# A change to a kernel

A Trainium2 kernel in Tile for eight cores. Each change is traced through the code before it is run; then its result is given, and at the end why.

## The inputs

From the reference program:

~~~python
D_MODEL = 1024
BATCH = 1
SEQ = 128
DEPTH = 1
DEC_BATCH = 1
DEC_SEQ = 512
PAST_LEN = 256
GRID_W = 64
ATT_WIDTH = D_MODEL // 2
CONV_WIDTH = D_MODEL - ATT_WIDTH
HEAD_DIM = 64
N_ATT_HEADS = ATT_WIDTH // HEAD_DIM
CONV_K = 3
WIN_ROWS_MAX = 8
WIN_COLS = 16
COL_BLOCK = 16
KEY_SPAN = COL_BLOCK + WIN_COLS
N_COL_BLOCKS = GRID_W // COL_BLOCK
CTX_Q_BLOCK = 128
N_GROUPS = 4
EXPERTS_PER_GROUP = 4
N_EXPERTS = N_GROUPS * EXPERTS_PER_GROUP
TOP_K = 2
D_EXPERT = D_MODEL // 4
ALPHA = (2 * DEPTH) ** 0.25
BETA = (8 * DEPTH) ** -0.25
LN_EPS = 1e-5
NEG_INF = -1e30
kernel_name = "hybrid_natten_shortconv_hmoe_diffusion_step"
_drawn_inputs = setup_float32
def setup_float32(seed: int = 0) -> dict:
    key = jax.random.key(0)
    ks = jax.random.split(key, 22)
    D = D_MODEL
    mix = ATT_WIDTH + CONV_WIDTH
    def nrm(k, shape, s):
        return s * jax.random.normal(k, shape, jnp.float32)
    return {
        "x_prompt": nrm(ks[0], (BATCH, SEQ, D), 1.0),
        "x_sample": nrm(ks[1], (DEC_BATCH, DEC_SEQ, D), 1.0),
        "cache_k": nrm(ks[2], (DEC_BATCH, DEPTH, N_ATT_HEADS, PAST_LEN, HEAD_DIM), 1.0),
        "cache_v": nrm(ks[3], (DEC_BATCH, DEPTH, N_ATT_HEADS, PAST_LEN, HEAD_DIM), 1.0),
        "c": nrm(ks[4], (DEC_BATCH, D), 1.0),
        "c_ctx": nrm(ks[5], (D,), 1.0),
        "w_ada": nrm(ks[6], (DEPTH, D, 6 * D), 0.5 * D ** -0.5),
        "b_ada": nrm(ks[7], (DEPTH, 6 * D), 0.02),
        "w_in": nrm(ks[8], (DEPTH, D, 3 * ATT_WIDTH + 3 * CONV_WIDTH), D ** -0.5),
        "conv_w": nrm(ks[9], (DEPTH, CONV_K, CONV_WIDTH), CONV_K ** -0.5),
        "rpb": nrm(ks[10], (DEPTH, N_ATT_HEADS, 2 * WIN_ROWS_MAX - 1, 2 * WIN_COLS - 1), 0.1),
        "w_out": nrm(ks[11], (DEPTH, mix, D), BETA * mix ** -0.5),
        "ln1_g": 1.0 + nrm(ks[12], (DEPTH, D), 0.02),
        "ln1_b": nrm(ks[13], (DEPTH, D), 0.02),
        "w_router_group": nrm(ks[14], (DEPTH, D, N_GROUPS), D ** -0.5),
        "b_router_group": nrm(ks[15], (DEPTH, N_GROUPS), 0.01),
        "w_router_expert": nrm(ks[16], (DEPTH, D, N_EXPERTS), D ** -0.5),
        "b_router_expert": nrm(ks[17], (DEPTH, N_EXPERTS), 0.01),
        "w_expert_in": nrm(ks[18], (DEPTH, N_EXPERTS, D, 2 * D_EXPERT), D ** -0.5),
        "w_expert_out": nrm(ks[19], (DEPTH, N_EXPERTS, D_EXPERT, D), BETA * D_EXPERT ** -0.5),
        "ln2_g": 1.0 + nrm(ks[20], (DEPTH, D), 0.02),
        "ln2_b": nrm(ks[21], (DEPTH, D), 0.02),
    }
def setup_float32(seed=0):
    import zlib
    import numpy as np
    out = dict(_drawn_inputs(seed))
    spreads = {}
    factors = {'cache_k': 8.0,
     'cache_v': 6.845,
     'rpb': 64.0,
     'ln1_g': 2.789,
     'b_router_group': 159.06,
     'b_router_expert': 45.259,
     'ln2_g': 25.804,
     'ln2_b': 23.994,
     'ln1_b': 3.844}
    for name, (base, spread) in spreads.items():
        noise = np.random.default_rng([zlib.crc32(name.encode()), seed]).standard_normal(out[name].shape)
        drawn = base * np.exp(spread * noise) if base else spread * noise
        out[name] = __import__('jax').numpy.asarray(drawn.astype(out[name].dtype))
    for name, factor in factors.items():
        out[name] = (out[name] * factor).astype(out[name].dtype)
    return out
def setup_inputs():
    return {k: jnp.asarray(v).astype(jnp.bfloat16) for k, v in setup_float32(0).items()}
~~~

## The kernel

This version passes the check below. Lines that stand in the diff are not repeated here, as marked.

~~~python
import numpy as np
import ml_dtypes
from concourse import mybir
import concourse.bass as bass
# ... lines 5 to 10 stand in the diff
GROUPS = [list(range(8))]
# ... lines 12 to 18 stand in the diff
        "cache_k": (None, None, C, None, None),
        "cache_v": (None, None, C, None, None),
        "c": (None, C),
        "c_ctx": (C,),
        "w_ada": (None, C, None),
        "conv_w": (None, None, C),
        "rpb": (None, C, None, None),
        "w_expert_in": (None, C, None, None),
        "w_expert_out": (None, C, None, None),
    }
def _consts():
    eye = np.eye(128, dtype=np.float32)
    rev = eye[::-1].copy()
    mask = np.zeros((128, 4, 32), np.float32)
    for p in range(128):
        q = 127 - p
        c = q % 16
        for n in range(4):
            qc = 16 * n + c
            cs = min(max(qc - 8, 0), 48)
            kc = KS[n] + np.arange(32)
            bad = ~((kc >= cs) & (kc < cs + 16))
            mask[p, n] = np.where(bad, -1e30, 0.0)
    return np.concatenate([eye, rev, mask.reshape(128, 128)], axis=1).astype(ml_dtypes.bfloat16)
def kernel(tc, ins, outs):
    nc = tc.nc
    import contextlib
    with contextlib.ExitStack() as st:
        pool = st.enter_context(tc.sbuf_pool(name="sbuf", bufs=1))
        wk = st.enter_context(tc.sbuf_pool(name="wk", bufs=2))
        pp = st.enter_context(tc.psum_pool(name="ps", bufs=8))
        dp = st.enter_context(tc.tile_pool(name="dram", bufs=1, space=bass.MemoryType.DRAM))
        _body(tc, nc, ins, outs, pool, wk, pp, dp)
# ... lines 52 to 71 stand in the diff
    S.dma_start(out=xin[:, 0], in_=ins["x_prompt"][0])
    S.dma_start(out=cst[:], in_=ctab[:])
    eye = cst[:, 0:128]
# ... lines 75 to 97 stand in the diff
    def after(dma, inst, why):
# ... lines 99 to 145 stand in the diff
                o = 2 * ((j - j0) * 8 + k)
                T.matmul(m[:, o:o + 2], lhsT=wada[:, j * 1024 + k:(j + 1) * 1024:8], rhs=scnd[:], start=True, stop=True)
        w = j1 - j0
# ... lines 149 to 161 stand in the diff
    for i in range(5):
        t = ps([128, 8, 128], BF)
# ... lines 164 to 178 stand in the diff
    vT = pool.tile([64, 640], BF, name="vT")
    vB = pool.tile([64, 4, 8, 32], BF, name="vB")
# ... lines 181 to 186 stand in the diff
    dg = pool.tile([64, 3, 128], BF, name="dg")
    P.tensor_copy(cwf[:], cw[:])
# ... lines 189 to 232 stand in the diff
            T.matmul(sp[:, 0:256], lhsT=rev, rhs=bm[:, n], start=True, stop=False)
            T.matmul(sp[:, 0:256], lhsT=q, rhs=klat[:, :, KS[n]:KS[n] + 32], start=False, stop=True)
            T.matmul(sp[:, 256:512], lhsT=q, rhs=ckT[:], start=True, stop=True)
        else:
            T.matmul(sp[:, 0:128], lhsT=qP[:], rhs=kT[:, 0:128], start=True, stop=True)
# ... lines 238 to 257 stand in the diff
    for n in range(4):
        for hw in range(2):
            T.transpose(t[:, 2 * n + hw], vB[:, n, 4 * hw:4 * hw + 4].rearrange("d w k -> d (w k)"), eye[0:64, 0:64])
    T.transpose(t[:, 8], vT[:, 0:128], eye[0:64, 0:64])
    V.tensor_copy(vt[:], t[:])
    for c0, ncol in ((0, 128), (129, 256), (385, 256)):
        cp = ps([128, 256])
        for i in range(3):
            T.matmul(cp[:, 0:ncol], lhsT=dg[:, i], rhs=yp[:, c0 + i:c0 + i + ncol], start=i == 0, stop=i == 2)
        if c0 == 0:
            V.tensor_tensor(mixL[H, :, 0:16], cp[H, 0:128].rearrange("p (s i) -> p s i", s=8),
                            bgT[H, 0:128].rearrange("p (s i) -> p s i", s=8), op=ALU.mult)
        else:
# ... lines 271 to 285 stand in the diff
            T.matmul(o[:], lhsT=vv, rhs=pt[n][:, a], start=a == 0, stop=a == len(vs) - 1)
        if n < 4:
# ... lines 288 to 381 stand in the diff
    V.tensor_scalar_mul(ngm, gm, -1.0)
    ge = pool.tile([80, 4], F32, name="ge")
    A.activation(ge[:], L[:, 0:4], AF.Exp, bias=ngm, accum_out=gs)
    oh = pool.tile([80, 4], F32, name="oh")
    V.tensor_scalar(oh[:], L[:, 0:4], gm, None, op0=ALU.is_ge)
    el = pool.tile([80, 4, 4], F32, name="el")
    V.tensor_tensor(el[:], L[:, 4:20].rearrange("t (g e) -> t g e", g=4), oh[:].unsqueeze(2).broadcast_to((80, 4, 4)), op=ALU.mult)
    e4 = pool.tile([80, 4], F32, name="e4")
    V.tensor_reduce(e4[:], el[:].rearrange("t g e -> t e g"), axis=AX.X, op=ALU.add)
    V.tensor_reduce(em, e4[:], axis=AX.X, op=ALU.max)
    V.tensor_scalar_mul(nem, em, -1.0)
    ex = pool.tile([80, 4], F32, name="ex")
    A.activation(ex[:], e4[:], AF.Exp, bias=nem)
    msk = pool.tile([80, 4], F32, name="msk")
    V.tensor_scalar(msk[:], e4[:], em, -1e30, op0=ALU.is_ge, op1=ALU.mult)
    V.tensor_tensor(msk[:], msk[:], e4[:], op=ALU.add)
    V.tensor_reduce(m2, msk[:], axis=AX.X, op=ALU.max)
    V.tensor_scalar(msk[:], e4[:], m2, None, op0=ALU.is_ge)
    V.tensor_tensor(ex[:], ex[:], msk[:], op=ALU.mult)
    V.tensor_reduce(ssum, ex[:], axis=AX.X, op=ALU.add)
    V.tensor_tensor(ssum, ssum, gs, op=ALU.mult)
    V.reciprocal(ssum, ssum)
    V.tensor_scalar_mul(ex[:], ex[:], ssum)
    gate = pool.tile([80, 16], BF, name="gate")
# ... lines 406 to 464 stand in the diff
~~~

## The check

Each version is built for the chip and then run in the instruction-level simulator with its race detector on. The run must end, and the outputs must be finite and agree with the reference within bounds. A version can fail by a data race, a semaphore race, a deadlock, NaN or inf, wrong values, a read of memory that it has not written, or a refusal by the build. The simulator fills memory that was never written with NaN and refuses most reads of bytes that still belong to an earlier tile. Tile gives a tile its slot at its first write; tiles of one tag take their slots in the order in which the code first writes them, while other ready work may be reordered; a deadlock over slots is found when the kernel is built. The race detector takes semaphore waits and drains, with what follows from them, as order. Queue order serves between TensorE's matmuls and transposes, except in the row-tile case below; on another engine it does not order a compute instruction's write after an earlier compute instruction's read, whatever the distance. It also counts as data races, when nothing orders them, two engines on one PSUM bank and 32-partition quadrant, reads included; two matmuls from different row tiles of one tiling mode into one bank and quadrant; and two Pool instructions in which different Q7 cores both read or both write the same 16 partitions, the cores being counted from each operand's start partition. A wait on an engine's compute instruction covers its earlier compute instructions. Most reads of SBUF or PSUM bytes last written under another tensor's name are refused, padding included.

## Change 1, to the kernel above

~~~diff
--- before.py
+++ after.py
@@ -5,6 +5,7 @@
 from concourse.bass import AP
 BF = mybir.dt.bfloat16
 F32 = mybir.dt.float32
+F32R = mybir.dt.float32r
 AF = mybir.ActivationFunctionType
 ALU = mybir.AluOpType
 AX = mybir.AxisListType
@@ -12,7 +13,6 @@
 ALPHA = 2.0 ** 0.25
 EPS = 1e-5
 KS = [0, 8, 24, 32]
-LN_EXP_SET = 6
 def input_shard_spec():
     C = ("core_a", "core_b", "hbm")
     return {
@@ -52,20 +52,21 @@
 def _body(tc, nc, ins, outs, pool, wk, pp, dp):
     def ps(shape, dt=F32):
         return pp.tile(shape, dt, name="ps", tag="ps")
-    def exchange(dst, src, **pat):
-        with tc.collective(replica_groups=GROUPS, shared_outs=[dst], sems=1) as cc:
+    def exchange(dst, src, stream=None, **pat):
+        with tc.collective(replica_groups=GROUPS, shared_outs=[dst], sems=1, stream=stream) as cc:
             (s,) = cc.sems
             n = cc.remote_dma_broadcast_einops(dst, src, remote_sem=s, **pat)
             cc.wait_inc(s, n, acquire=[dst])
             return cc.last_trigger
     V, A, P, T, S = nc.vector, nc.scalar, nc.gpsimd, nc.tensor, nc.sync
     spid = S.partition_id()
-    vpid = V.partition_id()
-    cnd = pool.tile([128, 2], BF, name="cnd")
-    S.dma_start(out=cnd[:, 0:1], in_=ins["c_ctx"].rearrange("(p o) -> p o", o=1))
-    S.dma_start(out=cnd[:, 1:2], in_=ins["c"].rearrange("o p -> p o"))
+    ppid = P.partition_id()
+    A.preload_act_table_set("natural_log_exp_and_others")
     wada = pool.tile([128, 6144], BF, name="wada", tag="big1")
     S.dma_start(out=wada[:, 0:2048], in_=ins["w_ada"][0][:, 0:2048])
+    cnd = pool.tile([128, 2], BF, name="cnd")
+    A.dma_start(out=cnd[:, 0:1], in_=ins["c_ctx"].rearrange("(p o) -> p o", o=1))
+    A.dma_start(out=cnd[:, 1:2], in_=ins["c"].rearrange("o p -> p o"))
     cst = pool.tile([128, 384], BF, name="cst")
     ctab = nc.inline_tensor(_consts(), name="cst_tab")
     xin = pool.tile([128, 5, 1024], BF, name="xin", tag="big2")
@@ -75,23 +76,22 @@
     rev = cst[:, 128:256]
     for i in range(4):
         S.dma_start(out=xin[:, 1 + i], in_=ins["x_sample"][0][128 * i:128 * i + 128, :])
-    rp = pool.tile([1, 32], BF, name="rp")
-    V.memset(rp[:], 0.0)
+    rp = pool.tile([1, 512], BF, name="rp")
+    P.memset(rp[:], 0.0)
     scr = dp.tile([1, 512], BF, name="scr")
-    A.dma_start(out=scr[0:1, 16:481], in_=ins["rpb"][0, 0].rearrange("a b -> (a b)").unsqueeze(0))
-    A.dma_start(out=scr[0:1, 0:16], in_=rp[0:1, 0:16])
-    A.dma_start(out=scr[0:1, 481:512], in_=rp[0:1, 0:31])
+    S.dma_start(out=rp[0:1, 16:481], in_=ins["rpb"][0, 0].rearrange("a b -> (a b)").unsqueeze(0))
+    bada = pool.tile([128, 6, 8], BF, name="bada")
+    S.dma_start(out=bada[:], in_=ins["b_ada"][0].rearrange("(j p k) -> p j k", j=6, k=8))
+    S.dma_start(out=scr[:], in_=rp[:])
     G = pool.tile([128, 265], BF, name="G")
     sb = scr[:]
-    bada = pool.tile([128, 6, 8], BF, name="bada")
-    A.dma_start(out=bada[:], in_=ins["b_ada"][0].rearrange("(j p k) -> p j k", j=6, k=8))
     win = pool.tile([128, 8, 6, 64], BF, name="win")
     ck = pool.tile([128, 2, 64], BF, name="ck")
     cv = pool.tile([128, 2, 64], BF, name="cv")
     lns = pool.tile([128, 4, 8], BF, name="lns")
     cw = pool.tile([64, 3], BF, name="cw")
     wr = pool.tile([128, 8, 20], BF, name="wr")
-    br = pool.tile([1, 20], BF, name="br")
+    br = pool.tile([20, 1], BF, name="br")
     wout = pool.tile([128, 8, 1024], BF, name="wout")
     we1 = pool.tile([128, 2, 8, 512], BF, name="we1")
     we2 = pool.tile([128, 2, 2, 1024], BF, name="we2")
@@ -99,47 +99,50 @@
         tc.add_manual_dep(dma.ins, inst.ins.name, mybir.DependencyInfo(mybir.DependencyClass.Sync, mybir.DependencyReason.DATA), reason=why)
     def loads_mid(gate):
         wv = ins["w_in"][0].rearrange("(p k) (s c) -> p k s c", k=8, s=6)
-        for s in range(6):
-            d = S.dma_start(out=win[:, :, s], in_=wv[:, :, s, bass.ds(spid * 64, 64)])
-            after(d, gate, "w_in behind the first exchange")
-        for d in (
-            S.dma_start(out=ck[:], in_=ins["cache_k"][0, 0, 0].rearrange("(a p) d -> p a d", p=128)),
-            S.dma_start(out=cw[:], in_=ins["conv_w"][0].rearrange("t c -> c t")),
-            S.dma_start(out=cv[:], in_=ins["cache_v"][0, 0, 0].rearrange("(a p) d -> p a d", p=128)),
-            S.dma_start(out=wada[:, 2048:6144], in_=ins["w_ada"][0][:, 2048:6144]),
-        ):
-            after(d, gate, "behind the first exchange")
+        def w(s):
+            after(S.dma_start(out=win[:, :, s], in_=wv[:, :, s, bass.ds(spid * 64, 64)]), gate, "behind the exchange")
+        def ld(o, i):
+            after(S.dma_start(out=o, in_=i), gate, "behind the exchange")
+        w(0)
+        w(1)
+        ld(G[:], AP(sb.tensor, sb.offset, [[31, 8], [1, 16], [1, 265]]))
+        ld(ck[:], ins["cache_k"][0, 0, 0].rearrange("(a p) d -> p a d", p=128))
+        for i in range(2, 6):
+            w(i)
+        ld(cw[:], ins["conv_w"][0].rearrange("t c -> c t"))
+        ld(cv[:], ins["cache_v"][0, 0, 0].rearrange("(a p) d -> p a d", p=128))
+        ld(wada[:, 2048:4096], ins["w_ada"][0][:, 2048:4096])
+        ld(wada[:, 4096:6144], ins["w_ada"][0][:, 4096:6144])
+        for i, nm in enumerate(["ln1_g", "ln1_b", "ln2_g", "ln2_b"]):
+            ld(lns[:, i], ins[nm][0].rearrange("(p k) -> p k", k=8))
+        ld(wr[:, :, 0:4], ins["w_router_group"][0].rearrange("(p k) g -> p k g", k=8))
+        ld(wr[:, :, 4:20], ins["w_router_expert"][0].rearrange("(p k) g -> p k g", k=8))
+        ld(br[0:4, :], ins["b_router_group"].rearrange("o g -> g o"))
+        ld(br[4:20, :], ins["b_router_expert"].rearrange("o g -> g o"))
         for q in range(2):
             for hh in range(2):
-                d = S.dma_start(out=wout[64 * hh:64 * hh + 64, 4 * q:4 * q + 4], in_=ins["w_out"][0][512 * hh + 256 * q:512 * hh + 256 * q + 256].rearrange("(r p) f -> p r f", p=64))
-                after(d, gate, "behind the first exchange")
-            if q == 0:
-                for i, nm in enumerate(["ln1_g", "ln1_b", "ln2_g", "ln2_b"]):
-                    after(S.dma_start(out=lns[:, i], in_=ins[nm][0].rearrange("(p k) -> p k", k=8)), gate, "small")
-        for d in (
-            S.dma_start(out=wr[:, :, 0:4], in_=ins["w_router_group"][0].rearrange("(p k) g -> p k g", k=8)),
-            S.dma_start(out=wr[:, :, 4:20], in_=ins["w_router_expert"][0].rearrange("(p k) g -> p k g", k=8)),
-            S.dma_start(out=br[0:1, 0:4], in_=ins["b_router_group"][:, :]),
-            S.dma_start(out=br[0:1, 4:20], in_=ins["b_router_expert"][:, :]),
-        ):
-            after(d, gate, "small")
+                ld(wout[64 * hh:64 * hh + 64, 4 * q:4 * q + 4], ins["w_out"][0][512 * hh + 256 * q:512 * hh + 256 * q + 256].rearrange("(r p) f -> p r f", p=64))
+        ld(we1[:, 0], ins["w_expert_in"][0, 0].rearrange("(p k) f -> p k f", k=8))
     def loads_late(gate):
-        for e in range(2):
-            after(S.dma_start(out=we1[:, e], in_=ins["w_expert_in"][0, e].rearrange("(p k) f -> p k f", k=8)), gate, "late")
-        for e in range(2):
-            after(S.dma_start(out=we2[:, e], in_=ins["w_expert_out"][0, e].rearrange("(j p) d -> p j d", p=128)), gate, "late")
+        for o, i in ((we1[:, 1], ins["w_expert_in"][0, 1].rearrange("(p k) f -> p k f", k=8)),
+                     (we2[:, 0], ins["w_expert_out"][0, 0].rearrange("(j p) d -> p j d", p=128)),
+                     (we2[:, 1], ins["w_expert_out"][0, 1].rearrange("(j p) d -> p j d", p=128))):
+            after(S.dma_start(out=o, in_=i), gate, "late")
     wrm = pool.tile([128, 512], BF, name="wrm")
     V.memset(wrm[:], 0.0)
     def warm(n, cols=512):
+        w = ps([128, cols])
         for _ in range(n):
-            w = ps([128, cols])
             T.matmul(w[:], lhsT=wrm[:, 0:128], rhs=wrm[:, 0:cols], start=True, stop=True)
     scnd = pool.tile([128, 2], BF, name="scnd")
-    A.activation(scnd[:], cnd[:], AF.Silu)
-    A.dma_start(out=G[:], in_=AP(sb.tensor, sb.offset, [[31, 8], [1, 16], [1, 265]]))
-    A.preload_act_table_set("natural_log_exp_and_others")
+    sg0 = pool.tile([128, 3, 2], F32, name="sg0")
+    V.tensor_scalar_max(sg0[:, 0], cnd[:], -80.0)
+    A.activation(sg0[:, 1], sg0[:, 0], AF.Exp, scale=-1.0)
+    V.tensor_scalar_add(sg0[:, 1], sg0[:, 1], 1.0)
+    V.reciprocal(sg0[:, 2], sg0[:, 1])
+    V.tensor_tensor(scnd[:], sg0[:, 0], sg0[:, 2], op=ALU.mult)
     mod = pool.tile([128, 6, 8, 2], F32, name="mod")
-    def modulation(j0, j1):
+    def modulation(j0, j1, eng, stream=None):
         m = ps([128, 512])
         for j in range(j0, j1):
             for k in range(8):
@@ -149,13 +152,13 @@
         part = pool.tile([128, w * 16], F32, name=f"mp{j0}")
         allp = pool.tile([128, 8, w * 16], F32, name=f"ma{j0}")
         cp = V.tensor_copy(part[:], m[:, 0:w * 16])
-        exchange(allp[:], part[:], repeat="R p f -> S p R f")
+        exchange(allp[:], part[:], stream=stream, repeat="R p f -> S p R f")
         ms = mod[:, j0:j1].rearrange("p a k c -> p (a k c)")
         V.tensor_reduce(ms, allp[:].rearrange("p r f -> p f r"), axis=AX.X, op=ALU.add)
         V.tensor_tensor(mod[:, j0:j1], mod[:, j0:j1], bada[:, j0:j1].unsqueeze(3).broadcast_to((128, w, 8, 2)), op=ALU.add)
         return cp
-    warm(6)
-    loads_mid(modulation(0, 2))
+    warm(8)
+    loads_mid(modulation(0, 2, V))
     V.tensor_scalar_add(mod[:, 1], mod[:, 1], 1.0)
     xT = pool.tile([128, 8, 640], BF, name="xT")
     hT = pool.tile([128, 8, 640], BF, name="hT")
@@ -164,15 +167,15 @@
         for k in range(8):
             T.transpose(t[:, k], xin[:, i, k::8], eye)
         (V.tensor_copy if i % 2 == 0 else A.copy)(xT[:, :, 128 * i:128 * i + 128], t[:])
-    for k in range(8):
-        for cnd_i, a, b in ((1, 128, 640), (0, 0, 128)):
+    warm(6)
+    for k in (0, 4, 6, 1, 5, 7, 2, 3):
+        for cnd_i, a, b in ((0, 0, 128), (1, 128, 640)):
             sc, bi = mod[:, 1, k, cnd_i:cnd_i + 1], mod[:, 0, k, cnd_i:cnd_i + 1]
-            if k in (2, 5):
+            if k in (4, 5):
                 A.activation(hT[:, k, a:b], xT[:, k, a:b], AF.Identity, scale=sc, bias=bi)
-            elif k == 7:
-                P.tensor_scalar(hT[:, k, a:b], xT[:, k, a:b], sc, bi, op0=ALU.mult, op1=ALU.add)
             else:
-                V.tensor_scalar(hT[:, k, a:b], xT[:, k, a:b], sc, bi, op0=ALU.mult, op1=ALU.add)
+                (P if k > 5 else V).tensor_scalar(hT[:, k, a:b], xT[:, k, a:b], sc, bi, op0=ALU.mult, op1=ALU.add)
+    KO = (0, 4, 6, 1, 5, 2, 7, 3)
     qB = pool.tile([64, 4, 8, 16], BF, name="qB")
     qP = pool.tile([64, 128], BF, name="qP")
     kT = pool.tile([64, 640], BF, name="kT")
@@ -181,6 +184,22 @@
     bgT = pool.tile([128, 640], F32, name="bgT")
     uT = pool.tile([64, 640], F32, name="uT")
     yp = pool.tile([64, 643], BF, name="yp")
+    mixL = pool.tile([128, 8, 80], BF, name="mixL")
+    H = slice(64, 128)
+    def ztile(s0):
+        zt = [ps([128, 320]) for _ in range(2)]
+        for k in KO:
+            l = win[:, k, s0:s0 + 2].rearrange("p a b -> p (a b)")
+            for h in range(2):
+                T.matmul(zt[h][:], lhsT=l, rhs=hT[:, k, 320 * h:320 * h + 320], start=k == KO[0], stop=k == KO[-1])
+        return zt
+    bm = pool.tile([128, 4, 256], BF, name="bm")
+    g = G[:]
+    for n in range(4):
+        x0 = [16, 8, 8, 0][n]
+        gv = AP(g.tensor, g.offset + x0, [list(g.ap[0]), [31, 8], [1, 32]])
+        P.tensor_tensor(bm[:, n].rearrange("p (w k) -> p w k", w=8), gv,
+                        cst[:, 256 + 32 * n:288 + 32 * n].unsqueeze(1).broadcast_to((128, 8, 32)), op=ALU.add)
     for c0 in (0, 129, 642):
         P.memset(yp[:, c0:c0 + 1], 0.0)
     cwf = pool.tile([64, 3], F32, name="cwf")
@@ -189,44 +208,30 @@
     P.memset(dg[:], 0.0)
     for i in range(3):
         P.tensor_scalar(dg[:, i, 64:128], eye[0:64, 0:64], cwf[:, i:i + 1], None, op0=ALU.mult)
-    mixL = pool.tile([128, 8, 80], BF, name="mixL")
-    H = slice(64, 128)
-    def ztile(s0):
-        zt = [ps([128, 320]) for _ in range(2)]
-        for k in range(8):
-            l = win[:, k, s0:s0 + 2].rearrange("p a b -> p (a b)")
-            for h in range(2):
-                T.matmul(zt[h][:], lhsT=l, rhs=hT[:, k, 320 * h:320 * h + 320], start=k == 0, stop=k == 7)
-        return zt
+    xo = pool.tile([128, 8, 80], F32, name="xo")
+    P.tensor_scalar_mul(xo[:, :, 0:16], xT[:, :, bass.ds(ppid * 16, 16)], ALPHA)
+    P.tensor_scalar_mul(xo[:, :, 16:80], xT[:, :, bass.ds(ppid * 64 + 128, 64)], ALPHA)
     zt = ztile(0)
-    for h in range(2):
-        sl = slice(320 * h, 320 * h + 320)
-        z, zo, r0, nr = (zt[h], 128 if h == 0 else 0, 3 * h, 3 + 2 * h)
-        A.mul(qB[:, :, r0:r0 + nr].rearrange("d n r c -> d r n c"),
-              z[0:64, zo:320].rearrange("d (r n c) -> d r n c", n=4, c=16), 0.125)
-        V.tensor_copy(kT[:, sl], z[64:128])
-        if h == 0:
-            A.mul(qP[:], z[0:64, 0:128], 0.125)
-    bm = pool.tile([128, 4, 256], BF, name="bm")
-    g = G[:]
-    for n in range(4):
-        x0 = [16, 8, 8, 0][n]
-        gv = AP(g.tensor, g.offset + x0, [list(g.ap[0]), [31, 8], [1, 32]])
-        P.tensor_tensor(bm[:, n].rearrange("p (w k) -> p w k", w=8), gv,
-                        cst[:, 256 + 32 * n:288 + 32 * n].unsqueeze(1).broadcast_to((128, 8, 32)), op=ALU.add)
     ckT = pool.tile([64, 256], BF, name="ckT")
     t = ps([64, 256], BF)
     for a in range(2):
         T.transpose(t[:, 128 * a:128 * a + 128], ck[:, a], eye)
-    V.tensor_copy(ckT[:], t[:])
+    A.copy(ckT[:], t[:])
+    for h in range(2):
+        sl = slice(320 * h, 320 * h + 320)
+        z, zo, r0, nr = (zt[h], 128 if h == 0 else 0, 3 * h, 3 + 2 * h)
+        V.tensor_copy(kT[:, sl], z[64:128])
+        A.mul(qB[:, :, r0:r0 + nr].rearrange("d n r c -> d r n c"),
+              z[0:64, zo:320].rearrange("d (r n c) -> d r n c", n=4, c=16), 0.125)
+    V.tensor_scalar_mul(qP[:], zt[0][0:64, 0:128], 0.125)
     klat = kT[:, 128:640].rearrange("d (w c) -> d w c", w=8)
     W = [512, 512, 512, 512, 128]
     small = pool.tile([128, 5, 4], F32, name="small")
     pr = [pool.tile([128, W[n]], BF, name=f"pr{n}") for n in range(5)]
     pt = [pool.tile([128, W[n] // 128, 128], BF, name=f"pt{n}") for n in range(5)]
-    order = [0, 1, 2, 3, 4]
+    zt = ztile(2)
     sps = {}
-    for n in order:
+    for n in range(5):
         sp = sps[n] = ps([128, 512])
         if n < 4:
             q = qB[:, n].rearrange("d r c -> d (r c)")
@@ -238,20 +243,27 @@
         nm, sm, ri = (small[:, n, i:i + 1] for i in range(3))
         V.tensor_reduce(nm, sp[:, 0:W[n]], axis=AX.X, op=ALU.max, negate=True)
         A.activation(pr[n][:], sp[:, 0:W[n]], AF.Exp, bias=nm, accum_out=sm)
-    zt = ztile(2)
-    vlat = vT[:, 128:640].rearrange("d (w c) -> d w c", w=8)
+        if n == 1:
+            vlat = vT[:, 128:640].rearrange("d (w c) -> d w c", w=8)
+            for h in range(2):
+                V.tensor_copy(vT[:, 320 * h:320 * h + 320], zt[h][0:64])
+                A.copy(bgT[H, 320 * h:320 * h + 320], zt[h][H])
+    zc = ztile(4)
+    for n in range(4):
+        (P if n % 2 else V).tensor_copy(vB[:, n], vlat[:, :, KS[n]:KS[n] + 32])
     for h in range(2):
-        sl = slice(320 * h, 320 * h + 320)
-        V.tensor_copy(vT[:, sl], zt[h][0:64])
-        A.copy(bgT[H, sl], zt[h][H])
-    for n in range(4):
-        P.tensor_copy(vB[:, n], vlat[:, :, KS[n]:KS[n] + 32])
-    zt = ztile(4)
-    for h in range(2):
-        A.copy(uT[:, 320 * h:320 * h + 320], zt[h][H])
-    V.tensor_tensor(yp[:, 1:129], zt[0][0:64, 0:128], uT[:, 0:128], op=ALU.mult)
-    V.tensor_tensor(yp[:, 130:322], zt[0][0:64, 128:320], uT[:, 128:320], op=ALU.mult)
-    V.tensor_tensor(yp[:, 322:642], zt[1][0:64, :], uT[:, 320:640], op=ALU.mult)
+        A.copy(uT[:, 320 * h:320 * h + 320], zc[h][H])
+    V.tensor_tensor(yp[:, 1:129], zc[0][0:64, 0:128], uT[:, 0:128], op=ALU.mult)
+    V.tensor_tensor(yp[:, 130:322], zc[0][0:64, 128:320], uT[:, 128:320], op=ALU.mult)
+    V.tensor_tensor(yp[:, 322:642], zc[1][0:64, :], uT[:, 320:640], op=ALU.mult)
+    for n in range(5):
+        nm, sm, ri = (small[:, n, i:i + 1] for i in range(3))
+        V.reciprocal(ri, sm)
+        V.tensor_scalar_mul(pr[n][:], pr[n][:], ri)
+        tp = ps([128, 4, 128], BF)
+        for a in range(W[n] // 128):
+            T.transpose(tp[:, a], pr[n][:, 128 * a:128 * a + 128], eye)
+        (V.tensor_copy if n % 2 else A.copy)(pt[n][:], tp[:, 0:W[n] // 128])
     vt = pool.tile([128, 9, 64], BF, name="vt")
     kv = pool.tile([128, 2, 64], BF, name="kv")
     t = ps([128, 9, 64], BF)
@@ -271,15 +283,7 @@
             r0 = (c0 - 129) // 64
             V.tensor_tensor(mixL[H, r0:r0 + 4, 16:80], cp[H, 0:256].rearrange("p (s i) -> p s i", s=4),
                             bgT[H, c0 - 1:c0 + 255].rearrange("p (s i) -> p s i", s=4), op=ALU.mult)
-    for n in order:
-        nm, sm, ri = (small[:, n, i:i + 1] for i in range(3))
-        V.reciprocal(ri, sm)
-        V.tensor_scalar_mul(pr[n][:], pr[n][:], ri)
-        tp = ps([128, 4, 128], BF)
-        for a in range(W[n] // 128):
-            T.transpose(tp[:, a], pr[n][:, 128 * a:128 * a + 128], eye)
-        (V.tensor_copy if n % 2 else A.copy)(pt[n][:], tp[:, 0:W[n] // 128])
-    for n in order:
+    for n in range(5):
         o = ps([64, 128])
         vs = [vt[:, 2 * n], vt[:, 2 * n + 1], cv[:, 0], cv[:, 1]] if n < 4 else [vt[:, 8]]
         for a, vv in enumerate(vs):
@@ -288,94 +292,108 @@
             (A.copy if n % 2 else V.tensor_copy)(mixL[0:64, :, 16 + 16 * n:32 + 16 * n], o[:].rearrange("d (r c) -> d r c", r=8))
         else:
             A.copy(mixL[0:64, :, 0:16], o[:].rearrange("d (s i) -> d s i", s=8))
-    modulation(2, 6)
-    def expand(name, src, kk=8):
-        e = pool.tile([128, 8, 80], F32, name=name)
-        P.tensor_copy(e[:, :, 0:16], src[:, :, 0:1].broadcast_to((128, 8, 16)))
-        P.tensor_copy(e[:, :, 16:80], src[:, :, 1:2].broadcast_to((128, 8, 64)))
-        return e
-    g1, b1, g2, b2 = (lns[:, i].unsqueeze(2) for i in range(4))
-    bc2 = lambda v: v.broadcast_to((128, 8, 2))
-    bc80 = lambda v: v.broadcast_to((128, 8, 80))
-    ga_e = expand("ga_e", mod[:, 2])
-    G1s = pool.tile([128, 8, 2], F32, name="G1s")
-    B1s = pool.tile([128, 8, 2], F32, name="B1s")
-    P.tensor_scalar_add(mod[:, 4], mod[:, 4], 1.0)
-    P.tensor_tensor(G1s[:], mod[:, 4], bc2(g1), op=ALU.mult)
-    P.tensor_tensor(B1s[:], mod[:, 4], bc2(b1), op=ALU.mult)
-    P.tensor_tensor(B1s[:], B1s[:], mod[:, 3], op=ALU.add)
-    G1 = expand("G1", G1s)
-    B1 = expand("B1", B1s)
-    gf_e = expand("gf_e", mod[:, 5])
-    xo = pool.tile([128, 8, 80], F32, name="xo")
-    V.tensor_scalar_mul(xo[:, :, 0:16], xT[:, :, bass.ds(vpid * 16, 16)], ALPHA)
-    V.tensor_scalar_mul(xo[:, :, 16:80], xT[:, :, bass.ds(vpid * 64 + 128, 64)], ALPHA)
     mixR = pool.tile([128, 8, 80], BF, name="mixR")
-    tr = exchange(mixR[:], mixL[:], rearrange="R p S f -> S p R f")
-    loads_late(tr)
+    loads_late(exchange(mixR[:], mixL[:], rearrange="R p S f -> S p R f"))
+    modulation(2, 6, V, stream="mod")
     t = ps([128, 64], BF)
     T.transpose(t[:], kT[:, 0:128], eye[0:64, 0:64])
     A.copy(kv[:, 0], t[:])
-    P.tensor_copy(kv[:, 1], vt[:, 8])
-    kvall = pool.tile([128, 8, 2, 64], BF, name="kvall")
-    exchange(kvall[:], kv[:], repeat="R p a d -> S p R a d")
-    S.dma_start(out=outs[2][0, 0].rearrange("h t d -> t h d"), in_=kvall[:, :, 0])
-    S.dma_start(out=outs[3][0, 0].rearrange("h t d -> t h d"), in_=kvall[:, :, 1])
-    x1p = pool.tile([128, 8, 2, 80], F32, name="x1p")
-    for hf in range(2):
-        mp = ps([128, 4, 80])
-        for kk in range(4):
-            k = 4 * hf + kk
+    A.copy(kv[:, 1], vt[:, 8])
+    lnf = pool.tile([128, 4, 8], F32, name="lnf")
+    P.tensor_copy(lnf[:], lns[:])
+    g1, b1, g2, b2 = (lnf[:, i] for i in range(4))
+    bc2 = lambda v: v.unsqueeze(2).broadcast_to((128, 8, 2))
+    G1 = pool.tile([128, 8, 2], F32, name="G1")
+    B1 = pool.tile([128, 8, 2], F32, name="B1")
+    ab = pool.tile([128, 2, 8], F32, name="ab")
+    V.tensor_scalar_add(mod[:, 4], mod[:, 4], 1.0)
+    V.tensor_tensor(G1[:], mod[:, 4], bc2(g1), op=ALU.mult)
+    V.tensor_tensor(B1[:], mod[:, 4], bc2(b1), op=ALU.mult)
+    V.tensor_tensor(B1[:], B1[:], mod[:, 3], op=ALU.add)
+    P.tensor_scalar_mul(ab[:], lnf[:, 0:2], ALPHA)
+    wrf = pool.tile([128, 8, 20], F32, name="wrf")
+    P.tensor_copy(wrf[:], wr[:])
+    wrG = pool.tile([128, 2, 8, 20], F32, name="wrG")
+    for c in range(2):
+        P.tensor_tensor(wrG[:, c], wrf[:], G1[:, :, c:c + 1].broadcast_to((128, 8, 20)), op=ALU.mult)
+    onesf = pool.tile([128, 128], F32, name="onesf")
+    ones = pool.tile([128, 128], F32R, name="ones")
+    P.memset(onesf[:], 1.0 / 1024)
+    P.tensor_copy(ones[:], onesf[:])
+    oneb = pool.tile([80, 128], BF, name="oneb")
+    P.memset(oneb[:], 1.0)
+    epst = pool.tile([128, 1], F32, name="epst")
+    P.memset(epst[:], EPS)
+    eyf = pool.tile([20, 20], F32, name="eyf")
+    P.tensor_copy(eyf[:], eye[0:20, 0:20])
+    lb = ps([20, 2])
+    for k in range(8):
+        T.matmul(lb[:], lhsT=wrf[:, k], rhs=B1[:, k], start=k == 0, stop=k == 7)
+    lbs = pool.tile([20, 2], F32, name="lbs")
+    V.tensor_tensor(lbs[:], lb[:], br[:].broadcast_to((20, 2)), op=ALU.add)
+    warm(6)
+    CO = ((0, 0, 16), (1, 16, 80))
+    x1p = pool.tile([128, 8, 2, 80], F32R, name="x1p")
+    for q in range(4):
+        mp = ps([128, 2, 80])
+        for kk in range(2):
+            k = 2 * q + kk
             for r in range(8):
                 T.matmul(mp[:, kk], lhsT=wout[:, r, k::8], rhs=mixR[:, r], start=r == 0, stop=r == 7)
-        hs = slice(4 * hf, 4 * hf + 4)
-        V.tensor_tensor(x1p[:, hs, 0], mp[:], ga_e[:, hs], op=ALU.mult)
-        V.tensor_tensor(x1p[:, hs, 0], x1p[:, hs, 0], xo[:, hs], op=ALU.add)
-    onesf = pool.tile([128, 128], F32, name="onesf")
-    P.memset(onesf[:], 1.0 / 1024)
-    epst = pool.tile([128, 1], F32, name="epst")
-    P.memset(epst[:], EPS)
-    def layer_norm(xp, xn, tag):
-        A.square(xp[:, :, 1], xp[:, :, 0])
-        stt = ps([128, 160])
-        for k in range(8):
-            T.matmul(stt[:], lhsT=onesf[:], rhs=xp[:, k].rearrange("p a t -> p (a t)"), start=k == 0, stop=k == 7)
-        mean = pool.tile([128, 80], F32, name="mean" + tag)
-        var = pool.tile([128, 80], F32, name="var" + tag)
-        V.tensor_copy(mean[:], stt[:, 0:80])
-        V.tensor_tensor(var[:], mean[:], mean[:], op=ALU.mult)
-        V.tensor_tensor(var[:], stt[:, 80:160], var[:], op=ALU.subtract)
+        for kk in range(2):
+            k = 2 * q + kk
+            for c, a, b in CO:
+                V.scalar_tensor_tensor(x1p[:, k, 0, a:b], mp[:, kk, a:b], mod[:, 2, k, c:c + 1], xo[:, k, a:b], op0=ALU.mult, op1=ALU.add)
+        ks = slice(2 * q, 2 * q + 2)
+        A.square(x1p[:, ks, 1], x1p[:, ks, 0])
+    def ln_stats(xp, n, tag):
+        stt = ps([128, 2 * n])
+        for k in range(8):
+            T.matmul(stt[:], lhsT=ones[:], rhs=xp[:, k].rearrange("p a t -> p (a t)"), start=k == 0, stop=k == 7)
+        mean = pool.tile([128, 2 * n], F32, name="mean" + tag)
+        var = pool.tile([128, n], F32, name="var" + tag)
+        V.tensor_copy(mean[:], stt[:])
+        V.tensor_tensor(var[:], mean[:, 0:n], mean[:, 0:n], op=ALU.mult)
+        V.tensor_tensor(var[:], mean[:, n:2 * n], var[:], op=ALU.subtract)
         A.activation(var[:], var[:], AF.Ln, bias=epst[:])
         A.activation(var[:], var[:], AF.Exp, scale=-0.5)
-        mb = mean[:].unsqueeze(1).broadcast_to((128, 8, 80))
-        rb = var[:].unsqueeze(1).broadcast_to((128, 8, 80))
-        V.tensor_tensor(xn[:], xp[:, :, 0], mb, op=ALU.subtract)
-        V.tensor_tensor(xn[:], xn[:], rb, op=ALU.mult)
+        return mean[:, 0:n], var[:]
     xn = pool.tile([128, 8, 80], F32, name="xn")
-    layer_norm(x1p, xn, "1")
-    t32 = pool.tile([128, 8, 80], F32, name="t32")
-    tb = pool.tile([128, 8, 80], BF, name="tb")
-    V.tensor_tensor(t32[:], xn[:], G1[:], op=ALU.mult)
-    V.tensor_tensor(t32[:], t32[:], B1[:], op=ALU.add)
-    A.copy(tb[:], t32[:])
-    tall = pool.tile([128, 8, 8, 80], BF, name="tall", tag="big2")
-    exchange(tall[:].rearrange("p r k t -> p r (k t)"), tb[:].rearrange("p k t -> p (k t)"), repeat="R p f -> S p R f")
-    x1a = pool.tile([128, 8, 80], F32, name="x1a")
-    P.tensor_tensor(x1a[:], xn[:], bc80(g1), op=ALU.mult)
-    P.tensor_tensor(x1a[:], x1a[:], bc80(b1), op=ALU.add)
-    P.tensor_scalar_mul(x1a[:], x1a[:], ALPHA)
-    wrf = pool.tile([128, 8, 20], F32, name="wrf")
-    P.tensor_copy(wrf[:], wr[:])
-    brf = pool.tile([1, 20], F32, name="brf")
-    P.tensor_copy(brf[:], br[:])
-    one1 = pool.tile([1, 80], F32, name="one1")
-    P.memset(one1[:], 1.0)
-    lg = ps([80, 20])
-    T.matmul(lg[:], lhsT=one1[:], rhs=brf[:], start=True, stop=False)
-    for k in range(8):
-        T.matmul(lg[:], lhsT=t32[:, k], rhs=wrf[:, k], start=False, stop=k == 7)
-    L = pool.tile([80, 20], F32, name="L")
-    V.tensor_copy(L[:], lg[:])
+    mean, rstd = ln_stats(x1p, 80, "1")
+    warm(4)
+    for ks in (slice(0, 4), slice(4, 8)):
+        V.tensor_tensor(xn[:, ks], x1p[:, ks, 0], mean.unsqueeze(1).broadcast_to((128, 4, 80)), op=ALU.subtract)
+    for ks in (slice(0, 4), slice(4, 8)):
+        V.tensor_tensor(xn[:, ks], xn[:, ks], rstd.unsqueeze(1).broadcast_to((128, 4, 80)), op=ALU.mult)
+    PC = ((16, 32, 1), (48, 32, 1), (0, 16, 0))
+    tbs = pool.tile([128, 2, 8, 32], BF, name="tbs")
+    tbp = pool.tile([128, 8, 16], BF, name="tbp")
+    for c in (1, 0):
+        for k in range(8):
+            a, b = (16, 80) if c else (0, 16)
+            o = tbs[:, :, k] if c else tbp[:, k]
+            i = xn[:, k, a:b].rearrange("p (h t) -> p h t", h=2) if c else xn[:, k, a:b]
+            if k in (2, 5):
+                A.activation(o, i, AF.Identity, scale=G1[:, k, c:c + 1], bias=B1[:, k, c:c + 1])
+            else:
+                (P if k in (3, 6) else V).tensor_scalar(o, i, G1[:, k, c:c + 1], B1[:, k, c:c + 1], op0=ALU.mult, op1=ALU.add)
+    srcs = [tbs[:, 0], tbs[:, 1], tbp[:]]
+    tall = [pool.tile([128, 8, 8, n], BF, name=f"tall{i}") for i, (_, n, _) in enumerate(PC)]
+    with tc.collective(replica_groups=GROUPS, shared_outs=[t[:] for t in tall], sems=3) as cc:
+        for i in range(3):
+            n = cc.remote_dma_broadcast_einops(tall[i][:].rearrange("p r k t -> p r (k t)"), srcs[i].rearrange("p k t -> p (k t)"),
+                                               remote_sem=cc.sems[i], repeat="R p f -> S p R f")
+        for i in range(3):
+            cc.wait_inc(cc.sems[i], n, acquire=[tall[i][:]])
+    lg = ps([20, 80])
+    for c, a, b in CO:
+        for k in range(8):
+            T.matmul(lg[:, a:b], lhsT=wrG[:, c, k], rhs=xn[:, k, a:b], start=k == 0, stop=k == 7)
+    LT = pool.tile([20, 80], F32, name="LT")
+    for c, a, b in CO:
+        V.tensor_scalar(LT[:, a:b], lg[:, a:b], lbs[:, c:c + 1], None, op0=ALU.add)
+    L = ps([80, 20])
+    T.transpose(L[:], LT[:], eyf[:])
     sc = pool.tile([80, 16], F32, name="sc")
     gm, ngm, gs, em, nem, m2, ssum = (sc[:, i:i + 1] for i in range(7))
     V.tensor_reduce(gm, L[:, 0:4], axis=AX.X, op=ALU.max)
@@ -406,59 +424,84 @@
     V.tensor_tensor(gate[:].rearrange("t (g e) -> t g e", g=4), oh[:].unsqueeze(2).broadcast_to((80, 4, 4)),
                     ex[:].unsqueeze(1).broadcast_to((80, 4, 4)), op=ALU.mult)
     gin = pool.tile([80, 8, 2], BF, name="gin")
-    exchange(gin[:], gate[:].rearrange("t (s e) -> t s e", s=8), rearrange="R t S e -> S t R e")
-    gbc = pool.tile([128, 2, 640], BF, name="gbc")
+    exchange(gin[:], gate[:].rearrange("t (s e) -> t s e", s=8), stream="gate", rearrange="R t S e -> S t R e")
+    gbc = pool.tile([128, 2, 8, 80], BF, name="gbc")
     for e in range(2):
+        gd = pool.tile([80, 8, 80], BF, name=f"gd{e}")
+        V.tensor_tensor(gd[:], eye[0:80, 0:80].unsqueeze(1).broadcast_to((80, 8, 80)), gin[:, :, e:e + 1].broadcast_to((80, 8, 80)), op=ALU.mult)
         for hf in range(2):
             gp = ps([128, 4, 80])
-            for rr in range(4):
-                r = 4 * hf + rr
-                T.matmul(gp[:, rr], lhsT=gin[:, r, e:e + 1].broadcast_to((80, 128)), rhs=eye[0:80, 0:80], start=True, stop=True)
-            V.tensor_copy(gbc[:, e, 320 * hf:320 * hf + 320], gp[:].rearrange("p a b -> p (a b)"))
-    act = pool.tile([128, 2, 2, 640], BF, name="act")
-    for e in range(2):
-        for j in range(2):
-            for hf in range(2):
-                pa, pu = ps([128, 4, 80]), ps([128, 4, 80])
-                for o, c0 in ((pa, 128 * j), (pu, 256 + 128 * j)):
+            T.matmul(gp[:], lhsT=oneb[:], rhs=gd[:, 4 * hf:4 * hf + 4], start=True, stop=True)
+            (A.copy if hf else V.tensor_copy)(gbc[:, e, 4 * hf:4 * hf + 4], gp[:])
+    x1a = pool.tile([128, 8, 80], F32, name="x1a")
+    for k in range(8):
+        P.tensor_scalar(x1a[:, k], xn[:, k], ab[:, 0, k:k + 1], ab[:, 1, k:k + 1], op0=ALU.mult, op1=ALU.add)
+    act = [pool.tile([128, 2, 2, 8, n], BF, name=f"act{i}") for i, (_, n, _) in enumerate(PC)]
+    yT = [pool.tile([128, 8, 8, n], BF, name=f"yT{i}") for i, (_, n, _) in enumerate(PC)]
+    yR = [pool.tile([128, 8, 8, n], BF, name=f"yR{i}") for i, (_, n, _) in enumerate(PC)]
+    def up(i):
+        c0, n, c = PC[i]
+        for e in range(2):
+            for j in range(2):
+                pa, pu = ps([128, 8, n]), ps([128, 8, n])
+                for o, f0 in ((pa, 128 * j), (pu, 256 + 128 * j)):
                     for k in range(8):
-                        T.matmul(o[:], lhsT=we1[:, e, k, c0:c0 + 128], rhs=tall[:, 4 * hf:4 * hf + 4, k], start=k == 0, stop=k == 7)
-                sl = slice(320 * hf, 320 * hf + 320)
-                sg = wk.tile([128, 320], BF, name="sg")
-                A.activation(sg[:], pa[:].rearrange("p a b -> p (a b)"), AF.Silu)
-                V.tensor_tensor(sg[:], sg[:], gbc[:, e, sl], op=ALU.mult)
-                V.tensor_tensor(act[:, e, j, sl], pu[:].rearrange("p a b -> p (a b)"), sg[:], op=ALU.mult)
-    xn2 = pool.tile([128, 8, 80], F32, name="xn2")
-    x2p = pool.tile([128, 8, 2, 80], F32, name="x2p")
-    for pc in range(2):
-        yT = pool.tile([128, 8, 4, 80], BF, name=f"yT{pc}")
-        yR = pool.tile([128, 8, 4, 80], BF, name=f"yR{pc}")
-        for kk in range(4):
-            k = 4 * pc + kk
-            for hf in range(2):
-                o = ps([128, 4, 80])
-                for i in range(4):
-                    e, j = i // 2, i % 2
-                    T.matmul(o[:].rearrange("p a b -> p (a b)"), lhsT=we2[:, e, j, k::8],
-                             rhs=act[:, e, j, 320 * hf:320 * hf + 320], start=i == 0, stop=i == 3)
-                (V.tensor_copy if hf else A.copy)(yT[:, 4 * hf:4 * hf + 4, kk], o[:])
-        exchange(yR[:], yT[:], rearrange="R p S k t -> S p R k t")
-        sp = ps([128, 4, 80])
+                        T.matmul(o[:], lhsT=we1[:, e, k, f0:f0 + 128], rhs=tall[i][:, :, k], start=k == 0, stop=k == 7)
+                sg = wk.tile([128, 8, n], BF, name=f"sg{i}")
+                A.activation(sg[:], pa[:], AF.Silu)
+                V.tensor_tensor(sg[:], sg[:], gbc[:, e, :, c0:c0 + n], op=ALU.mult)
+                V.tensor_tensor(act[i][:, e, j], pu[:], sg[:], op=ALU.mult)
+    def down(i):
+        c0, n, c = PC[i]
+        for k in range(8):
+            o = ps([128, 8, n])
+            for m in range(4):
+                T.matmul(o[:], lhsT=we2[:, m // 2, m % 2, k::8], rhs=act[i][:, m // 2, m % 2], start=m == 0, stop=m == 3)
+            gf = mod[:, 5, k, c:c + 1]
+            if k % 2:
+                V.tensor_scalar(yT[i][:, :, k], o[:], gf, None, op0=ALU.mult)
+            else:
+                A.activation(yT[i][:, :, k], o[:], AF.Copy, scale=gf)
+        exchange(yR[i][:].rearrange("p r k t -> p r (k t)"), yT[i][:].rearrange("p r k t -> p r (k t)"), stream=f"y{i}", rearrange="R p S f -> S p R f")
+    def tail(i):
+        c0, n, c = PC[i]
+        xp = pool.tile([128, 8, 2, n], F32R, name=f"x2p{i}")
+        sp = ps([128, 8, n])
         for r in range(8):
-            T.matmul(sp[:].rearrange("p a b -> p (a b)"), lhsT=eye, rhs=yR[:, r].rearrange("p k t -> p (k t)"), start=r == 0, stop=r == 7)
-        hs = slice(4 * pc, 4 * pc + 4)
-        V.tensor_tensor(x2p[:, hs, 0], sp[:], gf_e[:, hs], op=ALU.mult)
-        V.tensor_tensor(x2p[:, hs, 0], x2p[:, hs, 0], x1a[:, hs], op=ALU.add)
-    layer_norm(x2p, xn2, "2")
-    ob = pool.tile([128, 8, 80], BF, name="ob")
-    V.tensor_tensor(xn2[:], xn2[:], bc80(g2), op=ALU.mult)
-    V.tensor_tensor(ob[:], xn2[:], bc80(b2), op=ALU.add)
-    fin = pool.tile([80, 1024], BF, name="fin")
-    tp = ps([80, 8, 128], BF)
-    for k in range(8):
-        T.transpose(tp[:, k], ob[:, k], eye)
-    V.tensor_copy(fin[:].rearrange("t (p k) -> t k p", k=8), tp[:])
-    fall = pool.tile([80, 8, 1024], BF, name="fall", tag="big1")
-    exchange(fall[:], fin[:], repeat="R t d -> S t R d")
-    S.dma_start(out=outs[0][0].rearrange("(r i) d -> i r d", r=8), in_=fall[0:16])
-    A.dma_start(out=outs[1][0].rearrange("(r i) d -> i r d", r=8), in_=fall[16:80])
+            T.matmul(sp[:], lhsT=eye, rhs=yR[i][:, r], start=r == 0, stop=r == 7)
+        V.tensor_tensor(xp[:, :, 0], sp[:], x1a[:, :, c0:c0 + n], op=ALU.add)
+        A.square(xp[:, :, 1], xp[:, :, 0])
+        mean, rstd = ln_stats(xp, n, f"2{i}")
+        x = pool.tile([128, 8, n], F32, name=f"xn2{i}")
+        V.tensor_tensor(x[:], xp[:, :, 0], mean.unsqueeze(1).broadcast_to((128, 8, n)), op=ALU.subtract)
+        V.tensor_tensor(x[:], x[:], rstd.unsqueeze(1).broadcast_to((128, 8, n)), op=ALU.mult)
+        ob = pool.tile([128, 8, n], BF, name=f"ob{i}")
+        for k in range(8):
+            if k in (2, 5):
+                A.activation(ob[:, k], x[:, k], AF.Identity, scale=g2[:, k:k + 1], bias=b2[:, k:k + 1])
+            else:
+                (P if k in (3, 6) else V).tensor_scalar(ob[:, k], x[:, k], g2[:, k:k + 1], b2[:, k:k + 1], op0=ALU.mult, op1=ALU.add)
+        fin = pool.tile([n, 1024], BF, name=f"fin{i}")
+        tp = ps([n, 8, 128], BF)
+        for k in range(8):
+            T.transpose(tp[:, k], ob[:, k], eye)
+        V.tensor_copy(fin[:].rearrange("t (p k) -> t k p", k=8), tp[:])
+        fall = pool.tile([n, 8, 1024], BF, name=f"fall{i}", tag=("big1" if i == 0 else f"fall{i}"))
+        exchange(fall[:], fin[:], stream=f"f{i}", repeat="R t d -> S t R d")
+        if c == 0:
+            S.dma_start(out=outs[0][0].rearrange("(r i) d -> i r d", r=8), in_=fall[:])
+        else:
+            S.dma_start(out=outs[1][0].rearrange("(r i) d -> i r d", r=8)[c0 - 16:c0 - 16 + n], in_=fall[:])
+    up(0)
+    down(0)
+    kvall = pool.tile([128, 8, 2, 64], BF, name="kvall")
+    exchange(kvall[:], kv[:], stream="kv", repeat="R p a d -> S p R a d")
+    S.dma_start(out=outs[2][0, 0].rearrange("h t d -> t h d"), in_=kvall[:, :, 0])
+    S.dma_start(out=outs[3][0, 0].rearrange("h t d -> t h d"), in_=kvall[:, :, 1])
+    up(1)
+    tail(0)
+    down(1)
+    up(2)
+    tail(1)
+    down(2)
+    tail(2)
~~~

### Trace

1. Hunks in order.
 - Header: `F32R` added; `LN_EXP_SET` dropped.
 - `exchange` gains `stream`; `vpid` becomes `ppid`; condition loads move to the A queue.
 - `rp` grows to [1,512], `scr` is filled by one DMA, and `br` becomes [20,1].
 - `loads_mid`/`loads_late` are reordered; `G` loads inside the gate.
 - `warm` uses one PSUM tile; silu is built from Exp; `modulation` takes `eng` and `stream`.
 - `hT` engines and k order `KO`; `mixL`, `bm`, `xo` move up; `ztile(2)` and `ztile(4)` move.
 - The softmax transposes move before `vt`.
 - The first LN becomes F32R with `scalar_tensor_tensor`; router weights are folded into `wrG`, `lbs`.
 - `tall`, `act`, `yT`, `yR`, `x2p`, `xn2`, `ob`, `fin`, `fall` become three tiles each; `tag="big2"` goes from `tall`, and only `fall0` keeps `big1`.

2. `rp` and `scr`. `P.memset(rp[:], 0.0)` covers 512 elements, the rpb DMA overwrites 16 to 480 (465 elements), and `S.dma_start(out=scr[:], in_=rp[:])` writes all 512. The read of `G` reaches 7·31 + 15 + 264 = 496, inside 512. Everything read is written, under the name `scr`.

3. Silu of the condition. The input is clipped at -80, so `Exp` with scale -1 gives at most about 5.5e34, finite in fp32. Adding 1, taking the reciprocal and multiplying gives x·sigmoid(x). No inf arises.

4. `KO`. The tuple (0, 4, 6, 1, 5, 2, 7, 3) holds each k once; `start=k == KO[0]` fires at k=0 and `stop` at k=3. In the `hT` loop, k=4,5 go to A, 6,7 to P, and the rest to V, each k written for columns 0:128 and 128:640. All 640 columns are covered.

5. PSUM slots. Does holding `zt = ztile(2)` across the score loop run eight banks into a cycle? First writes run: two banks for `ztile(0)`, one for `ckT`, two for `ztile(2)`, then sp0 to sp4. The ninth and tenth tiles (sp3 and sp4) need two released banks, for example those of `ztile(0)`, whose readers (`kT`, `qB`, `qP` copies) need nothing later. `zc` follows and needs two more released banks, for example from `ckT` and the second `zt`, read at n == 1. Every wait points backward in code order, so no cycle appears.

6. Bank sizes. `ps([n, 8, 128], BF)` is 8·128·2 = 2048 bytes, one bank. `ps([128, 8, n])` at n=32 is 1024 bytes. `ps([128, 2, 80])` is 640. `m` is 512 fp32, 2048 bytes. None exceeds a bank.

7. Pool operands. `xo`, `bm`, `vB`, `wrG`, `eyf` and the `tbs` pieces all start at partition 0 on Pool, and none is in PSUM. Cores therefore keep their own 16 partitions. `xo` reads `xT` at `ppid * 16` and `ppid * 64 + 128`; at core 7 the last column is 639. In bounds.

8. Router algebra. The logit is the sum of (xn·G1 + B1)·w. `wrG` holds w·G1 per condition, `lb` holds w·B1 as [20,2], and `br` adds the bias per partition. `T.transpose(L[:], LT[:], eyf[:])` turns [20,80] into [80,20] in fp32. Later V instructions take `L` as their only PSUM tensor. The formula holds.

9. The three-semaphore collective. The loop keeps only the last `n` for all three waits, while pieces are 32, 32 and 16 columns. Whether the count depends on piece size is not printed; the receiving ranks are eight in each case. No fault can be shown from the lines.

10. Space in SBUF. The growth is large, so the pool `sbuf` (`bufs=1`) is added per partition. Tiles of one tag share slots sized to the largest; a tile without a tag has its own name as tag. The question is whether these slots still fit. First, the early tiles:
 - `big1` = max(12288, 16384) = 16384; `cst` 768; `xin` 10240; `rp` 1024; `bada` 96; `G` 530; `win` 6144; `ck`, `cv` 512; `lns`, `wr` 384: about 36,080.
 - `wout` 16384, `we1` 16384, `we2` 8192, `wrm` 1024: 41,984. Running 78,064.
 - `mod` 384 with the `mp` and `ma` tiles 3456: 3,840. Running 81,904.
 - `xT`, `hT`: 20,480. Running 102,384.
 - `qB` 1024, `qP` 256, `kT` 1280, `vT` 1280, `vB` 2048, `bgT` 2560, `uT` 2560, `yp` 1286, `mixL` 1280, `bm` 2048, `dg` 768, `xo` 2560, `ckT` 512: 19,462. Running 121,846.
 - `pr` 4352, `pt` 4352, `vt` 1152, `kv` 256, `mixR` 1280: 11,392. Running 133,238.

11. The later tiles:
 - `lnf` 128, `wrf` 640, `wrG` 1280, `onesf` 512, `ones` 512, `oneb` 256: 3,328. Running 136,566.
 - `x1p` 5120, `xn` 2560, first mean and var 960, `tbs` 1024, `tbp` 256: 9,920. Running 146,486.
 - `tall` 4096 + 4096 + 2048 = 10,240. Running 156,726.
 - `gbc` 2560, `gd` 2560, `x1a` 2560, `act` 5120: 12,800. Running 169,526.
 - `yT` 10,240 and `yR` 10,240. Running 190,006.
 - `x2p` 5120, `xn2` 2560, `ob` 1280, `fin` 3·2048 = 6144: 15,104. Running 205,110.
 - `kvall` 2048 and `wk`'s `sg` 2·1280 = 2560. Running 209,718.
 - `fall1` and `fall2`: each [n, 8, 1024] in bf16, 16,384 per partition whatever n is, together 32,768. Total about 242,486, small tiles not counted.

12. Against the limit. The Trainium skill's SBUF page gives 224 KiB (229,376 bytes) active and about 208 KiB (212,992) usable after the descriptor scratch. The total passes both, by about 29,000 and 13,000 bytes. As a check on the method, the passing kernel sums near 201,000: one `fall` in `big1`, `tall` in `xin`'s slot, four yT/yR tiles of 5120. It fits that way; without the two shared tags it would reach about 224,000. Narrow tiles save nothing, since bytes are reserved on all partitions.

13. Could dead tiles give room back? Both pools stay open in the `ExitStack` until `_body` ends, and `xT`, `hT` or `win` carry tags that no later tile uses. Only `fall0` is placed over a dead tile (`wada`). Nothing printed puts `fall1`, `fall2` or `tall` over another.

14. Weighing. Steps 2 to 8 close; step 9 stays open without evidence of a fault. The space excess is certain on every schedule and is met at allocation, before any instruction runs. The forecast is that the build refuses the kernel for lack of SBUF; the doubt is only whether the allocator overlays tags whose lifetimes do not meet.

Verdict before the run: the build refuses it (chance of passing: 18 in 100).

### Result

The version was refused by the build.

~~~text
ValueError: Not enough space for pool "sbuf" with 236.5625 kb per partition, max_allocated=0 in MemoryType.SB. There was 207.8740234375 kb per partition left
Pool allocated at kernel.py:54
~~~

## Trying a fix

Steps 10 to 13 found it: `sbuf` asks for 236.5625 kb per partition against 207.8740234375 kb left, and `wk` needs 2.5 kb more. `fall1` and `fall2` take 32 kb in fresh slots. Placing them over dead `wout` and `we1`, and `tall0` over `xin`, supplies 36 kb.

~~~diff
--- before.py
+++ after.py
@@ -93,6 +93,6 @@
     wr = pool.tile([128, 8, 20], BF, name="wr")
     br = pool.tile([20, 1], BF, name="br")
-    wout = pool.tile([128, 8, 1024], BF, name="wout")
-    we1 = pool.tile([128, 2, 8, 512], BF, name="we1")
+    wout = pool.tile([128, 8, 1024], BF, name="wout", tag="big3")
+    we1 = pool.tile([128, 2, 8, 512], BF, name="we1", tag="big4")
     we2 = pool.tile([128, 2, 2, 1024], BF, name="we2")
     def after(dma, inst, why):
@@ -379,5 +379,5 @@
                 (P if k in (3, 6) else V).tensor_scalar(o, i, G1[:, k, c:c + 1], B1[:, k, c:c + 1], op0=ALU.mult, op1=ALU.add)
     srcs = [tbs[:, 0], tbs[:, 1], tbp[:]]
-    tall = [pool.tile([128, 8, 8, n], BF, name=f"tall{i}") for i, (_, n, _) in enumerate(PC)]
+    tall = [pool.tile([128, 8, 8, n], BF, name=f"tall{i}", tag=("big2" if i == 0 else f"tall{i}")) for i, (_, n, _) in enumerate(PC)]
     with tc.collective(replica_groups=GROUPS, shared_outs=[t[:] for t in tall], sems=3) as cc:
         for i in range(3):
@@ -487,5 +487,5 @@
             T.transpose(tp[:, k], ob[:, k], eye)
         V.tensor_copy(fin[:].rearrange("t (p k) -> t k p", k=8), tp[:])
-        fall = pool.tile([n, 8, 1024], BF, name=f"fall{i}", tag=("big1" if i == 0 else f"fall{i}"))
+        fall = pool.tile([n, 8, 1024], BF, name=f"fall{i}", tag=("big1", "big3", "big4")[i])
         exchange(fall[:], fin[:], stream=f"f{i}", repeat="R t d -> S t R d")
         if c == 0:
~~~

The pool `sbuf` falls to 200.5625 kb, and with `wk` to about 203.1 kb, under 207.87. `wout` is last read for `x1p`, `we1` in `up(2)` and `xin` in the first transposes, all before the tiles placed over them are written, so no slot cycle appears. The remaining doubt is a second fault, in the many streams or the F32R statistics, which the refusal kept out of sight. Chance of passing: 66 in 100.

The patched version passed the check.

The run confirms that with these slots both pools fit and that nothing else in change 1 fails the check; the patched version was not run on a chip. It does not show that placing `tall0` over `xin` was needed. The patch cures the fault and keeps the change. It gives up freedom: `fall1`, `fall2` and `tall0` must wait until `wout`, `we1` and `xin` are released. `tall1` and `tall2` keep their own slots.

## Why change 1 failed

The fault is space. The rule is Tile's: each tag owns a slot as large as its biggest tile, and with `bufs=1` those slots add up whatever the lifetimes of their tiles. A tile on `n` partitions still reserves its bytes on all 128.

Before the change the single `fall` shared `big1` with `wada`, and `tall` shared `big2` with `xin`. That kept the sum under the limit.

On a chip. The build refuses this version, so no program exists and nothing reaches a chip.

The trace in hindsight. The forecast was right. Steps 10 to 13 decided it.

One count is false. Step 11 adds "`wk`'s `sg` 2·1280 = 2560" into a sum that step 10 announced for `sbuf`. Those bytes belong to `wk`. The listed `sbuf` tiles come to about 239,930. The omitted small tiles add about 1,970, and the remaining 340 or so are likely padding, giving the reported 236.5625 kb, or 242,240 bytes. The verdict is unaffected. Step 12 also names its two margins in the reverse order of its limits: about 13,000 bytes is its excess over the 229,376 active bytes, and about 29,000 its excess over the usable ones.

The refusal settles the doubt of step 14: tags whose lifetimes do not meet are not overlaid. It does not settle step 9's open count. Here each `repeat=` push, into an SBUF tile, adds 2 per sender whatever the piece size, so the last `n` serves all three waits; the patched version keeps those waits and passes.

To carry over. When a change splits one tile into several with their own names, add the pool up again per tag: a narrower partition dimension saves no bytes, and a tile that leaves a shared tag needs a slot of its own unless it is given another tile's tag.
